# A change to a kernel

A Trainium2 kernel in raw Bass. Each change is traced through the code before it is run; then its result is given, and at the end why.

## The inputs

From the reference program:

~~~python
D_MODEL = 1024
BATCH = 1
SEQ = 1024
DEPTH = 2
DEC_BATCH = 8
DEC_SEQ = 8
PAST_LEN = 2048
PAGE_SIZE = 128
CONV_DIM = D_MODEL // 4
CONV_GROUPS = 4
CONV_W = 3
HG_WIDTH = D_MODEL // 4
HG_HEADS = 4
HG_DK = HG_WIDTH // HG_HEADS
HG_DV = HG_WIDTH // HG_HEADS
HG_CHUNK = 64
ATT_WIDTH = D_MODEL // 2
HEAD_DIM = 64
N_HEADS = ATT_WIDTH // HEAD_DIM
N_KV = 4
KV_WIDTH = N_KV * HEAD_DIM
IDX_HEADS = 8
IDX_DIM = 32
TOPK_MAX = 256
Q_BLOCK = 128
MIX_WIDTH = CONV_DIM + HG_WIDTH + ATT_WIDTH
N_MEM = 256
X_HEADS = 4
X_HEAD_DIM = 128
X_WIDTH = X_HEADS * X_HEAD_DIM
D_FF = 4 * D_MODEL
ROPE_THETA = 10000.0
LN_EPS = 1e-5
DN_ALPHA = (2 * DEPTH) ** 0.25
DN_BETA = (8 * DEPTH) ** -0.25
SPLIT_SIZES = (CONV_DIM, CONV_DIM, CONV_DIM, HG_WIDTH, HG_WIDTH, HG_WIDTH, HG_WIDTH,
               ATT_WIDTH, KV_WIDTH, KV_WIDTH, IDX_HEADS * IDX_DIM, IDX_DIM, IDX_HEADS)
SPLIT_POINTS = tuple(int(s) for s in np.cumsum(SPLIT_SIZES)[:-1])
N_IN = sum(SPLIT_SIZES)
F32 = jnp.float32
~~~

The reference program's inputs, by name, type and shape:

~~~text
x_prompt: float32 [1, 1024, 1024]
x_sample: float32 [8, 8, 1024]
cache_k: float32 [2, 160, 128, 4, 64]
cache_v: float32 [2, 160, 128, 4, 64]
cache_kidx: float32 [2, 160, 128, 32]
state_hgrn: float32 [2, 8, 4, 64, 64]
state_conv: float32 [2, 8, 2, 256]
cache_mem_k: float32 [2, 8, 256, 4, 128]
cache_mem_v: float32 [2, 8, 256, 4, 128]
page_table: int32 [8, 16]
mem_prompt: float32 [1, 256, 1024]
w_in: float32 [2, 1024, 3112]
w_conv: float32 [2, 3, 256]
hg_lb_logits: float32 [2, 256]
hg_norm: float32 [2, 256]
w_out: float32 [2, 1024, 1024]
ln1_g: float32 [2, 1024]
ln1_b: float32 [2, 1024]
w_xq: float32 [2, 1024, 512]
w_xk: float32 [2, 1024, 512]
w_xv: float32 [2, 1024, 512]
w_xo: float32 [2, 512, 1024]
ln2_g: float32 [2, 1024]
ln2_b: float32 [2, 1024]
w_up: float32 [2, 1024, 4096]
w_down: float32 [2, 4096, 1024]
ln3_g: float32 [2, 1024]
ln3_b: float32 [2, 1024]
~~~

## The kernel

This version passes the check below. Parts that the changes do not touch are left out, as marked.

~~~python
from contextlib import ExitStack
import concourse.bass as bass
from concourse import mybir
F32 = mybir.dt.float32
F32R = mybir.dt.float32r
BF16 = mybir.dt.bfloat16
U8 = mybir.dt.uint8
I32 = mybir.dt.int32
ALU = mybir.AluOpType
ACT = mybir.ActivationFunctionType
AX = mybir.AxisListType.X
P = 128
D = 1024
DEPTH = 2
SEQ = 1024
DB, DT = 8, 8
NS = DB * DT
TOK = SEQ + NS
NT = SEQ // P + 1
KC = D // P
PAST, PAGE = 2048, 128
NPG = PAST // PAGE
NPHYS = DB * NPG * 5 // 4
TOPK = 256
HD, NKV, NH = 64, 4, 8
IH, ID = 8, 32
NMEM, XH, XD = 256, 4, 128
DFF = 4 * D
NIN = 3112
LS = PAST + NS
EPS = 1e-5
ALPHA = (2 * DEPTH) ** 0.25
NEG = -1e30
GONE = -3e38
PICKED = -2e38
# ... lines 36 to 56 left out
class Chain:
    def __init__(self, eng, sem):
        self.eng, self.sem, self.n = eng, sem, 0
    def mark(self, ins):
        self.n += 1
        ins.then_inc(self.sem, 1)
    def wait(self):
        self.eng.wait_ge(self.sem, self.n)
# ... lines 65 to 69 left out
def build(nc, i, o):
    ctx = ExitStack()
    with ctx:
# ... lines 73 to 77 left out
        par = ctx.enter_context(nc.sbuf_tensor("par", [P, NPAR], F32))
        small = ctx.enter_context(nc.sbuf_tensor("small", [P, 192], F32))
        pages = ctx.enter_context(nc.sbuf_tensor("pages", [1, DB * NPG], I32))
        ps = ctx.enter_context(nc.psum_tensor("ps", [P, 8 * 512], F32))
        sems, stacks, rest = [], [ctx], {}
        def sem(name):
            s = (stacks[-1]).enter_context(nc.semaphore(name))
            sems.append(s)
            return s
        def at(region, off, *dims):
            n = 1
            for x in dims:
                n *= x
            base = (OFF[region] if isinstance(region, str) else region) + off
            if base < NHEAD:
                v = ar[:, base:base + n]
            else:
                v = rest["f32"][:, base - NHEAD:base - NHEAD + n]
            if len(dims) == 2:
                v = v.rearrange("p (a b) -> p a b", a=dims[0])
            if len(dims) == 3:
                v = v.rearrange("p (a b c) -> p a b c", a=dims[0], b=dims[1])
            if len(dims) == 4:
                v = v.rearrange("p (a b c d) -> p a b c d", a=dims[0], b=dims[1], c=dims[2])
            return v
        def cs(name):
            return cst[:, CST[name][0]:CST[name][1]]
        def bank(n, w=512):
            return ps[:, n * 512:n * 512 + w]
        def tcol(t):
            return slice(t * P, t * P + rows(t))
        ident = cs("ident")
# ... lines 110 to 117 left out
        stat = small[:, 96:192]
        chd, cha, chp = sem("chain_dve"), sem("chain_act"), sem("chain_pool")
        s_c, s_cn, s_x0, s_lb = sem("const_in"), sem("const_narrow_in"), sem("x_in_y"), sem("lb_steps")
        with nc.Block() as block:
# ... lines 122 to 137 left out
                dve.tensor_copy(cst16[:, :], at("X", 0, NCST16))
                dve.tensor_copy(msk[:, :], at("X", NCST16, NMASK))
# ... lines 140 to 152 left out
            def _(act):
                act.wait_ge(s_lb, 17)
                act.wait_ge(chd, 2)
                act.activation(stat[:, 6:10], stat[:, 6:10], ACT.Exp).then_inc(s_lb, 1)
        def clear_all():
            with nc.Block() as block:
                @block.gpsimd
                def _(pool):
                    lo = min(s.num for s in sems)
                    hi = max(s.num for s in sems)
                    pool.sem_clear(range(lo, hi + 1))
        env = dict(nc=nc, i=i, o=o, at=at, cs=cs, bank=bank, tcol=tcol, ps=ps, sem=sem, ident=ident, ident16=ident16,
# ... lines 165 to 167 left out
        with nc.Fori(0, DEPTH) as layer:
            env["layer"] = layer
            with nc.sbuf_tensor("arena_rest", [P, NARENA - NHEAD], F32) as rest["f32"]:
# ... lines 171 to 179 left out
                half = ctx.enter_context(ExitStack())
# ... lines 181 to 183 left out
            with (nc.sbuf_tensor("ffn_raw", [P, FFN_RAW], F32) as rest["f32"],
                  nc.sbuf_tensor("ffn_parts", [P, FFN_PARTS], F32R) as env["parts"]):
                ffn_block(env)
            clear_all()
def chains(e, eng, which):
    c = Chain(eng, {"dve": e["chd"], "act": e["cha"], "pool": e["chp"]}[which])
    c.n = e["counts"][which]
# ... lines 191 to 202 stand in the diff
    jobs, off = [], 0
    for t in range(2, NT - 1):
        jobs.append((off, t, 0, (t + 1) * P))
        off += (t + 1) * P
    jobs += [(off, NT - 1, 0, 1024), (off + 1024, NT - 1, 1024, 1024), (off + 2048, NT - 1, 2048, NS)]
    return jobs, off
def index_block(e):
    nc, i, o, at, bank, tcol, sem, layer = (e[k] for k in ("nc", "i", "o", "at", "bank", "tcol", "sem", "layer"))
    ident, w_idx = e["ident"], e["w_idx"]
    X = at("X", 0, NT, D)
    XT = at("A", 0, KC, TOK)
    wb = at("W", 0, KC, 296)
    kitc = at("W", 4096, 2, PAST)
# ... lines 216 to 224 left out
    S = at("S", 0, 4224 + LS)
    jobs, _ = score_jobs()
    steps = [(j, h) for j in range(len(jobs)) for h in range(IH)]
    s_x = [sem(f"x_tiles{n}") for n in range(3)]
    s_w, s_kit, s_par, s_kid = (sem(n) for n in ("w_index", "cached_kidx", "params", "kidx_out"))
    s_tp, s_ta, s_td = sem("xt_done"), sem("xt_copied_act"), sem("xt_copied_dve")
    s_zp, s_zi, s_ro, s_qp, s_qk = (sem(n) for n in ("zidx_done", "zidx_copied", "roped", "qk_turned", "qk_copied"))
    s_qb, s_qz = sem("sample_q_spread"), sem("sample_q_zeroed")
    s_sp, s_sr, s_sd = sem("score_done"), sem("score_relu"), sem("score_added")
    with nc.Block() as block:
        @block.sync
        def _(sp):
# ... lines 237 to 240 left out
            sp.dma_start(X[0:NS, NT - 1, :], o["y_sample"].rearrange("b t d -> (b t) d")).then_inc(s_x[2], 16)
            sp.dma_start(wb, lay(i["w_in"], layer).rearrange("l (k p) n -> p (l k) n", p=P)[:, :, A_QI:NIN]
# ... lines 243 to 251 stand in the diff
            sp.dma_start(lay(o["kidx_sample"], layer).rearrange("l b t d -> (l b t) d"),
                         kio[0:NS, NT - 1, :]).then_inc(s_kid, 16)
            sp.wait_ge(s_kid, 32)
            sp.wait_ge(s_par, 16)
            sp.wait_ge(s_kit, 16 * DB * NPG)
        @block.tensor
        def _(pe):
# ... lines 259 to 293 left out
            for n, (j, h) in enumerate(steps):
                _, t, k0, w = jobs[j]
# ... lines 296 to 317 left out
        def _(act):
# ... lines 319 to 337 left out
            for n, (j, h) in enumerate(steps):
                _, t, k0, w = jobs[j]
# ... lines 340 to 349 left out
        def _(dve):
# ... lines 351 to 388 left out
            for n, (j, h) in enumerate(steps):
                off, t, k0, w = jobs[j]
# ... lines 391 to 413 left out
def mixer_block(e):
    nc, i, o, at, bank, tcol, sem, layer = (e[k] for k in ("nc", "i", "o", "at", "bank", "tcol", "sem", "layer"))
    ident, par, ps = e["ident"], e["par"], e["ps"]
# ... lines 417 to 419 left out
    kT = at("X", 4 * TOK, 2, TOK)
    V = at("X", 6 * TOK, NT, 256)
    S = at("S", 0, 4224 + LS)
    M16 = at("M", 0, 2304 + LS // 2).bitcast(BF16)
    CH, CB, CC, GQ = (at("C", n * 2 * TOK, 2, TOK) for n in range(4))
    GF, GG = CH, CC
    nU = 2 * (SEQ + 2)
    UP = at("U", 0, 2, SEQ + 2)
# ... lines 428 to 431 left out
    cst0 = par[:, 8:8 + 4 * DB].rearrange("p (c b j) -> p c b j", c=2, b=DB)
    s_wl = [sem(f"w_mix{n}") for n in range(2)]
# ... lines 434 to 443 stand in the diff
        "hg_zeroed", "hg_att", "hg_att_kept", "hg_k_turned", "hg_k_copied", "hg_update", "hg_state", "hg_o", "hg_o_copied"))
    s_vb, s_n1, s_n2, s_n3, s_n4 = (sem(n) for n in ("hg_v_spread", "hg_sq", "hg_sum", "hg_rs", "hg_norm"))
    BB = at("W", 0, 2, TOK)
    QT = at("W", 2 * TOK, 2, TOK)
    KH = at("W", 4 * TOK, 2, TOK)
# ... lines 449 to 456 stand in the diff
    KHT = at("M", 1792, 2, 256)
    lvl = lambda n: e["msk"][:, n * P:(n + 1) * P]
# ... lines 459 to 461 left out
    def products_until(g, n):
        c = 0
        for gg, (ta, tb) in enumerate(HG_GROUPS):
            for nn in range(8):
                for t in range(ta, tb):
                    c += not (t == NT - 1 and nn and LEVELS[nn - 1] >= DT)
                if (gg, nn) == (g, n):
                    return c
    with nc.Block() as block:
        @block.sync
        def _(sp):
            for n, (c0, w) in enumerate(WBLK):
                if n >= 2:
                    if n == 2:
                        sp.wait_ge(s_fp, 4)
                    if n == 3:
                        sp.wait_ge(s_fp, 8)
                    if n == 4:
                        sp.wait_ge(s_up, NT)
                    if n == 5:
                        sp.wait_ge(s_up, 2 * NT)
# ... lines 483 to 485 left out
                if n == 3:
# ... lines 487 to 491 left out
                    sp.dma_start(lay(o["v_prompt"], layer).rearrange("l b (t p) d -> p (l b t) d", p=P),
                                 V[:, 0:NT - 1, :]).then_inc(s_co, 16)
# ... lines 494 to 515 left out
        def _(pe):
# ... lines 517 to 567 left out
            def heads_att(t, lhs, rhs, c0):
                nonlocal na
                R = rows(t)
                if na >= 2:
                    pe.wait_ge(s_ad, na - 1)
                cols = slice(t * P - c0, t * P - c0 + R)
                for h in range(4):
                    c, hh = h // 2, h % 2
                    part = slice(64 * hh, 64 * hh + 64)
                    ins = pe.matmul(bank(2 * (na % 2) + hh)[0:R, c * P:c * P + R], lhs[part, c, cols],
                                    rhs[part, c, cols], start=True, stop=True)
                ins.then_inc(s_ap, 1)
                na += 1
# ... lines 581 to 631 left out
            for g, (ta, tb) in enumerate(HG_GROUPS):
                for n in range(8):
# ... lines 634 to 636 left out
                    else:
                        pe.wait_ge(s_kk, 1)
                        if g == 0:
                            pe.wait_ge(s_hz, 1)
                    for t in range(ta, tb):
# ... lines 642 to 648 stand in the diff
                if g == 0:
                    pe.wait_ge(s_qs, 1)
# ... lines 651 to 661 left out
        def _(act):
# ... lines 663 to 665 left out
            def feat():
                f = nf[0]
                nf[0] += 1
                act.wait_ge(s_fp, f + 1)
                if f == 8:
                    act.wait_ge(s_cu, 1)
                act.copy(dst[f // 2][:, f % 2, :], ps[:, (f % 2) * 1536:(f % 2) * 1536 + TOK]).then_inc(s_fe, 1)
            def turned(n, t, chunks):
                act.wait_ge(s_rp, n + 1)
                src = bank(n % 2, chunks * P).rearrange("p (c s) -> p c s", c=chunks)[:, :, 0:rows(t)]
                if chunks == 2:
                    act.copy(kT[:, :, tcol(t)], src).then_inc(s_re, 1)
                else:
                    act.mul(qT[:, :, tcol(t)], src, HD ** -0.5).then_inc(s_re, 1)
            for _ in range(8):
                feat()
            for n in range(2):
                for t in range(NT):
                    u, R = NT * n + t, rows(t)
                    act.wait_ge(s_up, u + 1)
                    if u >= 2:
                        act.wait_ge(s_rot, u - 1)
                    if n == 0:
                        act.copy(V[0:R, t, :], bank(6 + u % 2)[0:R, 256:512])
                        act.copy(zk[0:R, u % 2, 0:256], bank(6 + u % 2)[0:R, 0:256]).then_inc(s_ue, 1)
                    else:
                        act.copy(zk[0:R, u % 2, :], bank(6 + u % 2)[0:R, :]).then_inc(s_ue, 1)
                    if t >= 2:
                        turned(NT * n + t - 2, t - 2, 2 + 2 * n)
                for t in (NT - 2, NT - 1):
# ... lines 696 to 724 stand in the diff
                    if t >= 2:
                        act.wait_ge(s_pp, t - 1)
                    act.copy(KHT[0:R, t % 2, :], bank(4, 256)[0:R, :]).then_inc(s_ke, 1)
                    act.wait_ge(s_op, t + 1)
                    for hh in range(2):
                        part = slice(64 * hh, 64 * hh + 64)
# ... lines 731 to 736 stand in the diff
            for n in range(2):
                ins = act.activation(E0[:, n, :], ps[:, n * 1536:n * 1536 + TOK], ACT.Identity,
                                     bias=e["eps_t"], scale=1.0 / HD)
                ch.mark(ins)
            ch.wait()
            ch(act.activation(KH, E0, ACT.Ln))
            act.activation(KH, KH, ACT.Exp, scale=-0.5).then_inc(s_n3, 1)
            keep(e, ch, "act")
        @block.gpsimd
        def _(pool):
# ... lines 747 to 750 left out
            pool.wait_ge(s_fe, 6)
# ... lines 752 to 756 left out
            pool.engine_nop().then_inc(s_cu, 1)
            def rotate(n, t, w):
# ... lines 759 to 779 left out
                else:
# ... lines 781 to 793 left out
                    pool.engine_nop().then_inc(s_rot, 1)
# ... lines 795 to 798 left out
            for c in range(2):
                for part in range(3):
                    a = 512 * part
                    if part < 2:
                        dst, src, n = CB[:, c, a:a + 512], lambda j: UP[:, c, a + j:a + j + 512], 512
                    else:
                        dst, src, n = (CB[:, c, SEQ:TOK].rearrange("p (b s) -> p b s", b=DB),
# ... lines 806 to 810 left out
                    ch(pool.tensor_scalar(a1, src(1), w0[:, 1, c:c + 1], None, ALU.mult))
                    ch(pool.tensor_tensor(a0, a0, a1, ALU.add))
                    ch(pool.tensor_scalar(a1, src(2), w0[:, 2, c:c + 1], None, ALU.mult))
# ... lines 814 to 827 stand in the diff
                ch.mark(pool.tensor_scalar(GF[:, c, :], GF[:, c, :], e["oml"][:, c:c + 1], e["lb"][:, c:c + 1],
                                           ALU.mult, ALU.add))
# ... lines 830 to 846 stand in the diff
                    m = LEVELS[n - 1]
                    ww = w if m < DT or g < 2 else 2 * P
# ... lines 849 to 855 stand in the diff
                        ch.mark(pool.tensor_tensor(out[c][:, :, 0, :], ref, b[c][:, :, 0, :], ALU.subtract))
                        ch.mark(pool.tensor_tensor(out[c][:, :, 1, :], b[c][:, :, 1, :], ref, ALU.subtract))
# ... lines 858 to 864 stand in the diff
                    ch.wait()
# ... lines 866 to 875 stand in the diff
                        mult(n)
            for h in range(4):
                if h == 0:
                    pool.wait_ge(s_hin, 16)
                else:
                    pool.wait_ge(s_pp, NT - 1 + h)
                pool.tensor_tensor(VB[0:NS], GI[0:NS, NT - 1, h * HD:(h + 1) * HD].unsqueeze(1).broadcast_to([NS, DB, HD]),
                                   e["cs"]("batch")[0:NS].unsqueeze(2).broadcast_to([NS, DB, HD]), ALU.mult
                                   ).then_inc(s_vb, 1)
            pool.wait_ge(s_oe, NT)
            for c in range(2):
                ch.mark(pool.tensor_scalar(GG[:, c, :], GG[:, c, :], hgn[:, c:c + 1], None, ALU.mult))
            ch.wait()
            pool.wait_ge(s_n1, 1)
            pool.tensor_tensor(YT[:, 2:4, :], YT[:, 2:4, :], GG, ALU.mult).then_inc(s_n4, 1)
            keep(e, ch, "pool")
# ... lines 892 to 914 stand in the diff
            for x in sel[:5]:
# ... lines 916 to 929 stand in the diff
                for n in range(8):
                    m = LEVELS[n - 1] if n else 0
                    for t in range(ta, tb):
# ... lines 933 to 935 left out
                        dve.wait_ge(s_ap, na + 1)
                        if g and n == 0:
                            dve.wait_ge(s_op, t - 2)
                        src = ps[:, 1024 * (na % 2):1024 * (na % 2) + 1024].rearrange("p (b s) -> p b s", b=2)
                        out = att[:, slot(t), :].rearrange("p (b s) -> p b s", b=2)
                        for b in range(2):
                            ins = dve.copy_predicated(
                                out[0:R, b, :].rearrange("p (c s) -> p c s", c=2)[:, :, 0:R],
                                lvl(n)[0:R, 0:R].unsqueeze(1).broadcast_to([R, 2, R]),
# ... lines 945 to 954 stand in the diff
                        if t == 0:
                            dve.wait_ge(s_E, 1)
# ... lines 957 to 980 left out
            ch.wait()
            for c in range(2):
                ch(dve.tensor_tensor(QT[:, c, :], KH[:, c, :], E0[:, c, :], ALU.mult))
                ch(dve.scalar_tensor_tensor(QT[:, c, :], QT[:, c, :], -0.5, KH[:, c, :], ALU.mult, ALU.mult))
# ... lines 985 to 993 stand in the diff
    ident, ident16, ps = e["ident"], e["ident16"], e["ps"]
# ... lines 995 to 1008 stand in the diff
    s_zs, s_zm, s_ze, s_zn, s_zt, s_zp, s_zo = (sem(n) for n in (
        "ss_done", "ss_max", "ss_exp", "ss_scaled", "ss_turned", "ss_pv", "ss_out"))
    s_zt_copied = sem("ss_turned_copied")
    groups, by_step = [], {}
    for n in range(nsteps + 1):
        mine = []
        if n < nsteps:
            for j0 in range(0, n // NH + 1, 4):
                mine.append(("p", n, j0, min(4, n // NH + 1 - j0)))
        if n % NH == 0 and n:
            mine.append(("y", n // NH - 1, 0, 4))
# ... lines 1020 to 1029 stand in the diff
        eng.wait_ge(s_tg, q + 1)
        kind, n, j0, cnt = g
        if kind == "p":
            if n >= 2:
                eng.wait_ge(s_pv, n - 1)
            ins = copy(PT[:, n % 2, j0 * P:(j0 + cnt) * P], bank(4 + q % 2, cnt * P))
        else:
            ins = copy(YT[:, 4:8, tcol(n)], bank(4 + q % 2).rearrange("p (c s) -> p c s", c=4))
        ins.then_inc((s_ga, s_gd)[q % 2], 1)
    with nc.Block() as block:
# ... lines 1040 to 1052 stand in the diff
                t, h = divmod(n, NH)
                W = (t + 1) * P
                kv, g = divmod(h, 2)
# ... lines 1056 to 1067 left out
            for n in range(nsteps + 1):
                if n + 1 < nsteps:
                    scores(n + 1)
                for q, (kind, x, j0, cnt) in by_step[n]:
# ... lines 1072 to 1078 left out
                    else:
                        pe.wait_ge(s_on, x + 1)
# ... lines 1081 to 1084 left out
                if n < nsteps:
                    t, h = divmod(n, NH)
                    if h == 0 and t >= 2:
                        pe.wait_ge(s_on, t - 1)
                    for q, (kind, x, j0, cnt) in by_step[n]:
# ... lines 1090 to 1092 left out
                        for j in range(j0, j0 + cnt):
                            ins = pe.matmul(bank(6 + t % 2)[:, h * HD:(h + 1) * HD], PT[:, n % 2, j * P:(j + 1) * P],
                                            V[:, j, (h // 2) * HD:(h // 2 + 1) * HD],
# ... lines 1096 to 1107 stand in the diff
                    b = min(a + 512, LS)
                    pe.matmul(ps[:, a:b], e["spread"][0:NS, bp, :], M16[0:NS, 4608 + a:4608 + b],
                              start=True, stop=False, skip_group_check=True)
# ... lines 1111 to 1118 stand in the diff
                for g in range(5):
                    cnt = min(4, NPG + 1 - 4 * g)
                    if 5 * bp + g >= 2:
                        pe.wait_ge(s_zt_copied, 5 * bp + g - 1)
                    for k in range(cnt):
                        j = 4 * g + k
                        w = P if j < NPG else NS
                        ins = pe.transpose(bank(5 + (5 * bp + g) % 2)[0:w, k * P:(k + 1) * P],
                                           PS[:, j * P:j * P + w], ident)
# ... lines 1128 to 1145 stand in the diff
                W = (n // NH + 1) * P
                act.wait_ge(s_mx, n + 1)
                if n >= 2:
                    act.wait_ge(s_tg, max(q for q, g in by_step[n - 2] if g[0] == "p") + 1)
                if n % NH == 0 and n >= 2 * NH:
                    act.wait_ge(s_on, n // NH - 1)
# ... lines 1152 to 1162 left out
            for bp in range(DB // 2):
                act.wait_ge(s_zm, bp + 1)
                if bp:
                    act.wait_ge(s_zt, 5 * bp)
                act.activation(PS, ps[:, 0:LS], ACT.Exp, bias=NM[:, 0:1], accum_out=RS[:, 0:1]).then_inc(s_ze, 1)
                for g in range(5):
# ... lines 1169 to 1187 stand in the diff
                for pair in range(2):
                    for g in range(2):
# ... lines 1190 to 1192 left out
            ch.wait()
            dve.engine_nop().then_inc(s_qa, 1)
            def rowmax(n):
                W = (n // NH + 1) * P
# ... lines 1197 to 1202 left out
            for n in range(nsteps + 1):
                if n + 1 < nsteps:
                    rowmax(n + 1)
                if n and n % NH == 0:
# ... lines 1207 to 1214 left out
                    dve.tensor_tensor(yo[:, t % 2, :].rearrange("p (h d) -> p h d", h=NH),
                                      bank(6 + t % 2).rearrange("p (h d) -> p h d", h=NH),
                                      ri.unsqueeze(2).broadcast_to([P, NH, HD]), ALU.mult).then_inc(s_on, 1)
# ... lines 1218 to 1239 stand in the diff
class Norm:
    def __init__(self, e, name, X, lnt):
        self.e, self.X, self.g, self.b = e, X, lnt[:, 0:D], lnt[:, D:2 * D]
        sem = e["sem"]
# ... lines 1244 to 1248 left out
    def load(self, sp, n, layer):
        sp.dma_start(self.g, lay(self.e["i"]["ln"], layer)[:, n, :].broadcast_to([P, D])).then_inc(self.in_, 16)
        sp.dma_start(self.b, lay(self.e["i"]["ln"], layer)[:, n + 1, :].broadcast_to([P, D])).then_inc(self.in_, 16)
    def stats(self, ch, dve, t):
        R, k = rows(t), t % 2
# ... lines 1254 to 1256 left out
        ch.wait()
# ... lines 1258 to 1261 left out
        R, k = rows(t), t % 2
# ... lines 1263 to 1267 left out
        R, k = rows(t), t % 2
# ... lines 1269 to 1277 left out
        R = rows(t)
# ... lines 1279 to 1284 left out
def out_block(e):
    nc, i, o, at, bank, tcol, sem, layer = (e[k] for k in ("nc", "i", "o", "at", "bank", "tcol", "sem", "layer"))
    ident, ps = e["ident"], e["ps"]
    X, YT = at("X", 0, NT, D), at("A", 0, KC, TOK)
# ... lines 1289 to 1403 left out
def cross_block(e):
    nc, i, o, at, bank, tcol, sem, layer = (e[k] for k in ("nc", "i", "o", "at", "bank", "tcol", "sem", "layer"))
    ident, ps = e["ident"], e["ps"]
    X, HT = at("X", 0, NT, D), at("A", 0, KC, TOK)
# ... lines 1408 to 1410 left out
    r0 = 2048 + XH * TOK
# ... lines 1412 to 1618 left out
def ffn_block(e):
    nc, i, o, at, bank, tcol, sem, layer = (e[k] for k in ("nc", "i", "o", "at", "bank", "tcol", "sem", "layer"))
    ps = e["ps"]
    X, HT = at("X", 0, NT, D), at("A", 0, KC, TOK)
# ... lines 1623 to 1814 left out
    for n, half in ((64, 32), (32, 16)):
# ... lines 1816 to 1833 left out
    for bp in range(4):
# ... lines 1835 to 1848 left out
def kernel(**inputs):
# ... lines 1850 to 1856 left out
    par = np.concatenate([chunks(x["w_conv"]).reshape(DEPTH, P, 6), chunks(x["hg_norm"]).reshape(DEPTH, P, 2),
                          np.transpose(x["state_conv"].reshape(DEPTH, DB, 2, 2, P), (0, 4, 3, 1, 2)).reshape(DEPTH, P, 32)],
                         axis=2)
    arrays = {
        "x_prompt": x["x_prompt"], "x_sample": x["x_sample"],
# ... lines 1862 to 1869 stand in the diff
        "memT": x["mem_prompt"][0].T,
        "page_table": x["page_table"].reshape(1, DB * NPG),
# ... lines 1872 to 1878 left out
    ins = {k: nc.dram_tensor("in_" + k, v.shape, mybir.dt.from_np(v.dtype), kind="ExternalInput").ap()
           for k, v in arrays.items()}
# ... lines 1881 to 1886 left out
    kv = lambda a, b, s: a.reshape(DEPTH, b, s, NKV, HD)
# ... lines 1888 to 1891 left out
~~~

## The check

Each version is built for the chip and then run in the instruction-level simulator with its race detector on. The run must end, and the outputs must be finite and agree with the reference within bounds. A version can fail by a data race, a semaphore race, a deadlock, NaN or inf, wrong values, a read of memory that it has not written, or a refusal by the build. The simulator fills memory that was never written with NaN and refuses most reads of bytes that still belong to an earlier tile.

## Change 1, to the kernel above

~~~diff
--- before.py
+++ after.py
@@ -191,12 +191,31 @@
     return c
 def keep(e, c, which):
     e["counts"][which] = c.n
-def for_pages(eng, e, b, load):
-    with eng.Fori(0, NPG // 4) as q:
-        phys = [eng.value_load(e["pages"][0:1, bass.ds(b * NPG + q * 4 + k, 1)], min_val=0, max_val=NPHYS - 1)
-                for k in range(4)]
-        for k in range(4):
-            load(q * 4 + k, bass.ds(e["layer"] * NPHYS + phys[k], 1))
+def selections():
+    jobs, soff = score_jobs()
+    return [(off, w, P, t * (t + 1) // 2 * P) for off, t, _, w in jobs[:6]], (soff, LS, NS, 4608)
+def topk(e, dve, ch):
+    S, M16, top = e["at"]("S", 0, 4224 + LS), e["at"]("M", 0, 2304 + LS // 2).bitcast(BF16), e["stat"][:, 80:88]
+    s_k1, s_k2 = e["s_topk"]
+    def rounds(x, count):
+        off, w, R, _ = x
+        s = S[0:R, off:off + w]
+        for k in range(count):
+            dve.max(top[0:R], s).then_inc(s_k1, 1)
+            dve.wait_ge(s_k1, k + 1)
+            dve.match_replace(s, top[0:R], s, GONE).then_inc(s_k2, 1)
+            dve.wait_ge(s_k2, k + 1)
+        dve.sem_clear(s_k1)
+        dve.sem_clear(s_k2)
+    def mark_picked(x):
+        off, w, R, moff = x
+        ch(dve.tensor_scalar(M16[0:R, moff:moff + w], S[0:R, off:off + w], PICKED, NEG, ALU.is_gt, ALU.mult))
+    return rounds, mark_picked
+def for_pages(eng, e, first, load):
+    phys = [eng.value_load(e["pages"][0:1, first + k:first + k + 1], min_val=0, max_val=NPHYS - 1)
+            for k in range(NPG // 2)]
+    for k in range(NPG // 2):
+        load(k, bass.ds(e["layer"] * NPHYS + phys[k], 1))
 def lay(x, layer):
     return x[bass.ds(layer, 1)]
 def score_jobs():
@@ -243,9 +262,11 @@
                          ).then_inc(s_w, 16)
             sp.dma_start(e["par"][:, :], lay(i["params"], layer).rearrange("l p n -> (l p) n")).then_inc(s_par, 16)
             for b in range(DB):
-                for_pages(sp, e, b, lambda pg, page: sp.dma_start(
-                    kitc[32 * (b % 4):32 * (b % 4) + 32, b // 4, bass.ds(pg * PAGE, PAGE)],
-                    i["kidxT"][page].rearrange("n d s -> (n d) s")).then_inc(s_kit, 16))
+                for half in range(2):
+                    k0 = half * (PAST // 2)
+                    for_pages(sp, e, b * NPG + half * (NPG // 2), lambda pg, page: sp.dma_start(
+                        kitc[32 * (b % 4):32 * (b % 4) + 32, b // 4, k0 + pg * PAGE:k0 + (pg + 1) * PAGE],
+                        i["kidxT"][page].rearrange("n d s -> (n d) s")).then_inc(s_kit, 16))
             sp.wait_ge(s_ro, NT)
             sp.dma_start(lay(o["kidx_prompt"], layer).rearrange("l b (t p) d -> p (l b t) d", p=P),
                          kio[:, 0:NT - 1, :]).then_inc(s_kid, 16)
@@ -434,10 +455,10 @@
     s_fp, s_fe, s_up, s_ue, s_rp, s_re, s_rot = (sem(n) for n in (
         "feat_done", "feat_copied", "tok_done", "tok_copied", "rot_turned", "rot_copied", "rotated"))
     s_krd = [sem(f"k_rows_out{n}") for n in range(2)]
-    s_qs = sem("hg_qk_scaled")
+    s_qs, s_kd, s_tk = sem("hg_qk_scaled"), sem("hg_end_diff"), sem("topk_tiles_done")
     s_cu, s_cv, s_co = (sem(n) for n in ("conv_u", "conv_done", "mix_out"))
     s_hin, s_oa = sem("hg_state_in"), sem("hg_sample_att_o")
-    s_k1, s_k2 = sem("topk_max"), sem("topk_gone")
+    e["s_topk"] = sem("topk_max"), sem("topk_gone")
     s_sg, s_lf, s_kk, s_b, s_D, s_E, s_G = (sem(n) for n in (
         "hg_sigmoid", "hg_logf", "hg_gate", "hg_cumsum", "hg_diff", "hg_exp", "hg_level"))
     s_hz, s_ap, s_ad, s_kp, s_ke, s_pp, s_sv, s_op, s_oe = (sem(n) for n in (
@@ -449,8 +470,8 @@
     S0 = at("W", 6 * TOK, DB, 2, HD)
     VB = at("W", 6 * TOK + 1024, DB, HD)
     E0 = at("A", 4 * TOK, 2, TOK)
-    GL = [at("A", 6 * TOK + 768 * n, 2, 384) for n in range(2)]
-    KK = CB
+    GL = [at("A", 6 * TOK, 2, 384), at("S", 2 * TOK, 2, 384), at("A", 6 * TOK + 768, 2, 384)]
+    KK = at("S", 0, 2, TOK)
     YT = at("A", 0, KC, TOK)
     att = at("U", 0, 4, 512)
     slot = lambda t: t % 3 if t < NT - 1 else 3
@@ -642,7 +663,7 @@
                         if t == NT - 1 and m >= DT:
                             continue
                         if n:
-                            heads_att(t, GL[n % 2], GL[n % 2], ta * P)
+                            heads_att(t, GL[(7 * g + n) % 3], GL[(7 * g + n) % 3], ta * P)
                         else:
                             heads_att(t, KK, GQ, 0)
                 pe.wait_ge(s_ad, na)
@@ -696,29 +717,27 @@
                     turned(NT * n + t, t, 2 + 2 * n)
             feat()
             feat()
+            act.wait_ge(s_fe, 10)
+            act.activation(GF, GF, ACT.Sigmoid).then_inc(s_sg, 1)
             for t in range(NT):
                 u, R = 2 * NT + t, rows(t)
                 act.wait_ge(s_up, u + 1)
                 act.copy(GI[0:R, t, :], bank(6 + u % 2, 256)[0:R, :]).then_inc(s_ue, 1)
+            act.wait_ge(s_kk, 1)
+            act.activation(GF, GF, ACT.Ln).then_inc(s_lf, 1)
             feat()
             feat()
-            act.wait_ge(s_fe, 12)
-            act.activation(GG, GG, ACT.Sigmoid)
-            act.activation(GF, GF, ACT.Sigmoid).then_inc(s_sg, 1)
-            act.wait_ge(s_cv, 2)
-            act.wait_ge(s_kk, 1)
-            act.activation(GF, GF, ACT.Ln).then_inc(s_lf, 1)
             act.wait_ge(s_b, 1)
             act.activation(E0, BB, ACT.Exp).then_inc(s_E, 1)
-            act.wait_ge(s_D, 1)
+            act.wait_ge(s_kd, 1)
             act.activation(KH, KH, ACT.Exp).then_inc(s_E, 1)
-            nt = 0
             for g, (ta, tb) in enumerate(HG_GROUPS):
                 w = min(tb * P, TOK) - ta * P
                 for n in range(1, 8):
                     ww = w if LEVELS[n - 1] < DT or g < 2 else 2 * P
-                    act.wait_ge(s_D, 1 + 7 * g + n)
-                    act.activation(GL[n % 2][:, :, 0:ww], GL[n % 2][:, :, 0:ww], ACT.Exp).then_inc(s_E, 1)
+                    x = GL[(7 * g + n) % 3][:, :, 0:ww]
+                    act.wait_ge(s_D, 7 * g + n)
+                    act.activation(x, x, ACT.Exp).then_inc(s_E, 1)
                 for t in range(ta, tb):
                     R = rows(t)
                     act.wait_ge(s_kp, t + 1)
@@ -731,6 +750,8 @@
                         ins = act.copy(YT[part, 2:4, tcol(t)],
                                        bank(5 + hh, 256)[part].rearrange("p (c s) -> p c s", c=2)[:, :, 0:R])
                     ins.then_inc(s_oe, 1)
+            act.wait_ge(s_fe, 12)
+            act.activation(GG, GG, ACT.Sigmoid)
             act.wait_ge(s_oe, NT)
             act.activation(QT, YT[:, 2:4, :], ACT.Square).then_inc(s_n1, 1)
             act.wait_ge(s_n2, 1)
@@ -814,14 +835,11 @@
                     ch(pool.tensor_tensor(a0, a0, a1, ALU.add))
                     ch(pool.tensor_tensor(dst, dst, a0, ALU.mult))
             pool.engine_nop().then_inc(s_cv, 1)
-            pool.wait_ge(s_fp, 12)
-            pool.wait_ge(s_up, 3 * NT)
-            ch(pool.tensor_copy(YT[:, 0:2, :], CB))
-            pool.engine_nop().then_inc(s_cv, 1)
             pool.wait_ge(s_co, 64)
             ch(pool.memset(st(0), 0.0))
             pool.memset(at("U", 0, 2048), 0.0).then_inc(s_hz, 1)
             pool.wait_ge(s_sg, 1)
+            pool.wait_ge(s_tk, 1)
             ch(pool.tensor_scalar(KK, GF, -1.0, 1.0, ALU.mult, ALU.add))
             for c in range(2):
                 ch.mark(pool.tensor_scalar(KK[:, c, :], KK[:, c, :], e["oml"][:, c:c + 1], None, ALU.mult))
@@ -830,17 +848,6 @@
             ch.wait()
             pool.engine_nop().then_inc(s_kk, 1)
             pool.wait_ge(s_b, 1)
-            for c in range(2):
-                for v, n, m in ((slice(0, SEQ), NT - 1, P), (slice(SEQ, TOK), DB, DT)):
-                    bv = BB[:, c, v].rearrange("p (n m) -> p n m", m=m)
-                    ch.mark(pool.tensor_tensor(KH[:, c, v].rearrange("p (n m) -> p n m", m=m),
-                                               bv[:, :, m - 1:m].broadcast_to([P, n, m]), bv, ALU.subtract))
-            ch.wait()
-            pool.engine_nop().then_inc(s_D, 1)
-            pool.wait_ge(s_E, 2)
-            ch.mark(pool.tensor_tensor(QT, GQ, E0, ALU.mult))
-            ch(pool.tensor_tensor(KH, KK, KH, ALU.mult))
-            pool.engine_nop().then_inc(s_qs, 1)
             for g, (ta, tb) in enumerate(HG_GROUPS):
                 w = min(tb * P, TOK) - ta * P
                 def views(n, x, c0):
@@ -849,7 +856,13 @@
                     return [x[:, c, c0:c0 + ww].rearrange("p (n a m) -> p n a m", a=2, m=m) for c in range(2)]
                 def diff(n):
                     m = LEVELS[n - 1]
-                    out, b = views(n, GL[n % 2], 0), views(n, BB, ta * P)
+                    L = 7 * g + n
+                    if L == 2:
+                        pool.wait_ge(s_fp, 12)
+                        pool.wait_ge(s_up, 3 * NT)
+                    if L > 3:
+                        pool.wait_ge(s_ap, products_until((L - 4) // 7, (L - 4) % 7 + 1))
+                    out, b = views(n, GL[L % 3], 0), views(n, BB, ta * P)
                     for c in range(2):
                         nb = b[c].shape[1]
                         ref = b[c][:, :, 0, m - 1:m].broadcast_to([P, nb, m])
@@ -858,7 +871,7 @@
                     ch.wait()
                     pool.engine_nop().then_inc(s_D, 1)
                 def mult(n):
-                    out, k, q = views(n, GL[n % 2], 0), views(n, KK, ta * P), views(n, GQ, ta * P)
+                    out, k, q = views(n, GL[(7 * g + n) % 3], 0), views(n, KK, ta * P), views(n, GQ, ta * P)
                     for c in range(2):
                         ch.mark(pool.tensor_tensor(out[c][:, :, 0, :], out[c][:, :, 0, :], k[c][:, :, 0, :], ALU.mult))
                         ch.mark(pool.tensor_tensor(out[c][:, :, 1, :], out[c][:, :, 1, :], q[c][:, :, 1, :], ALU.mult))
@@ -866,10 +879,6 @@
                     pool.engine_nop().then_inc(s_G, 1)
                 for n in range(8):
                     if n < 7:
-                        if n >= 2:
-                            pool.wait_ge(s_ap, products_until(g, n - 1))
-                        elif g:
-                            pool.wait_ge(s_ap, products_until(g - 1, 7 - n))
                         diff(n + 1)
                     if n:
                         pool.wait_ge(s_E, 2 + 7 * g + n)
@@ -892,23 +901,8 @@
         @block.vector
         def _(dve):
             ch = chains(e, dve, "dve")
-            jobs, soff = score_jobs()
-            sel = [(off, w, P, t * (t + 1) // 2 * P) for off, t, _, w in jobs[:6]] + [(soff, LS, NS, 4608)]
-            top = e["stat"][:, 0:8]
-            def rounds(x, count):
-                off, w, R, _ = x
-                s = S[0:R, off:off + w]
-                for k in range(count):
-                    dve.max(top[0:R], s).then_inc(s_k1, 1)
-                    dve.wait_ge(s_k1, k + 1)
-                    dve.match_replace(s, top[0:R], s, GONE).then_inc(s_k2, 1)
-                    dve.wait_ge(s_k2, k + 1)
-                dve.sem_clear(s_k1)
-                dve.sem_clear(s_k2)
-            def mark_picked(x):
-                off, w, R, moff = x
-                ch.mark(dve.tensor_scalar(M16[0:R, moff:moff + w], S[0:R, off:off + w], PICKED, NEG,
-                                          ALU.is_gt, ALU.mult))
+            sel, _ = selections()
+            rounds, mark_picked = topk(e, dve, ch)
             ch.mark(dve.tensor_copy(M16[:, 0:P], e["causal"]))
             ch.mark(dve.memset(M16[:, P:2 * P], 0.0))
             ch.mark(dve.tensor_copy(M16[:, 2 * P:3 * P], e["causal"]))
@@ -916,14 +910,23 @@
                 with dve.Fori(0, TOPK // 8 // 4) as _:
                     rounds(x, 4)
                 mark_picked(x)
-            with dve.Fori(0, TOPK // 8 // 8) as _:
-                rounds(sel[6], 4)
+            dve.engine_nop().then_inc(s_tk, 1)
             dve.wait_ge(s_lf, 1)
-            dve.wait_ge(s_fp, 12)
             dve.wait_ge(s_up, 3 * NT)
             for c in range(2):
                 ins = dve.tensor_tensor_scan(BB[:, c, :], e["start16"], GF[:, c, :], 0.0, ALU.mult, ALU.add)
             ins.then_inc(s_b, 1)
+            dve.wait_ge(s_b, 1)
+            dve.wait_ge(s_fp, 12)
+            for c in range(2):
+                for v, n, m in ((slice(0, SEQ), NT - 1, P), (slice(SEQ, TOK), DB, DT)):
+                    bv = BB[:, c, v].rearrange("p (n m) -> p n m", m=m)
+                    ch.mark(dve.tensor_tensor(KH[:, c, v].rearrange("p (n m) -> p n m", m=m),
+                                              bv[:, :, m - 1:m].broadcast_to([P, n, m]), bv, ALU.subtract))
+            ch.wait()
+            dve.engine_nop().then_inc(s_kd, 1)
+            dve.wait_ge(s_cv, 1)
+            ch.mark(dve.tensor_copy(YT[:, 0:2, :], CB))
             na = 0
             dve.wait_ge(s_hz, 1)
             for g, (ta, tb) in enumerate(HG_GROUPS):
@@ -945,10 +948,12 @@
                                 src[0:R, b, 0:256].rearrange("p (c s) -> p c s", c=2)[:, :, 0:R])
                         ins.then_inc(s_ad, 1)
                         na += 1
-                    if g == 0:
-                        rounds(sel[6], TOPK // 8 // 16)
-                    else:
-                        rounds(sel[5], TOPK // 8 // 16)
+                    rounds(sel[5], 1 + (g == 2))
+                    if g == 0 and n == 2:
+                        dve.wait_ge(s_E, 2)
+                        ch.mark(dve.tensor_tensor(QT, GQ, E0, ALU.mult))
+                        ch(dve.tensor_tensor(KH, KK, KH, ALU.mult))
+                        dve.engine_nop().then_inc(s_qs, 1)
                 for t in range(ta, tb):
                     if t < NT - 1:
                         dve.wait_ge(s_pp, t + 1)
@@ -985,9 +990,7 @@
                 ch(dve.scalar_tensor_tensor(QT[:, c, :], QT[:, c, :], 1.5, KH[:, c, :], ALU.add, ALU.mult))
             dve.wait_ge(s_n4, 1)
             ch(dve.tensor_tensor(YT[:, 2:4, :], YT[:, 2:4, :], QT, ALU.mult))
-            for x in sel[5:]:
-                mark_picked(x)
-            ch.wait()
+            mark_picked(sel[5])
             keep(e, ch, "dve")
 def attend_block(e):
     nc, i, o, at, bank, tcol, sem, layer = (e[k] for k in ("nc", "i", "o", "at", "bank", "tcol", "sem", "layer"))
@@ -995,14 +998,15 @@
     qT, kT, V = at("X", 0, 4, TOK), at("X", 4 * TOK, 2, TOK), at("X", 6 * TOK, NT, 256)
     YT = at("A", 0, KC, TOK)
     M16 = at("M", 0, 2304 + LS // 2).bitcast(BF16)
-    KC_ = [at("W", 4096 * n, 2, PAST) for n in range(2)]
-    VC = [at("C", 4096 * n, NPG, 256) for n in range(2)]
+    KV = [[at(*x, NPG // 2, 512) for x in half] for half in (
+        (("W", 0), ("W", 4096)), (("C", 0), ("C", 4096)), (("X", 0), ("S", 0)))]
     Pb, PT = at("S", 0, 2, SEQ), at("S", 2 * SEQ, 2, SEQ)
     PS, PTS = at("S", 4 * SEQ, LS), at("G", 0, NPG + 1, P)
-    yo, QA = at("U", 0, 2, 512), at("U", 1024, DB, 2, 32)
+    yo, QA, YR = at("U", 0, 2, 512), at("U", 1024, DB, 2, 32), at("U", 1536, 256)
     RS, NM, RI = e["stat"][:, 0:16], e["stat"][:, 16:18], e["stat"][:, 24:40]
     nsteps = (NT - 1) * NH
-    s_kc, s_vc = [sem(f"k_cached{n}") for n in range(2)], [sem(f"v_cached{n}") for n in range(2)]
+    s_kv = [sem(f"kv_cached{n}") for n in range(3)]
+    s_zk, s_zv, s_zw = sem("ss_mask"), sem("ss_o_copied"), sem("ss_o_turned")
     s_ss, s_mx, s_ex, s_tg, s_ga, s_gd, s_pv, s_on = (sem(n) for n in (
         "s_done", "s_max", "s_exp", "p_turned", "p_copied_act", "p_copied_dve", "pv_done", "o_scaled"))
     s_qz, s_qa = sem("qa_zeroed"), sem("qa_ready")
@@ -1020,10 +1024,6 @@
         by_step[n] = [(len(groups) + k, g) for k, g in enumerate(mine)]
         groups += mine
     ngp = len(groups)
-    def values_in(eng, b):
-        for_pages(eng, e, b, lambda pg, page: eng.dma_start(
-            VC[b % 2][:, bass.ds(pg, 1), :].rearrange("p a n -> p (a n)"),
-            i["cache_v"][page].rearrange("n s d -> (n s) d")).then_inc(s_vc[b % 2], 16))
     def waits_group(eng, q):
         eng.wait_ge((s_ga, s_gd)[q % 2], q // 2 + 1)
     def copy_group(eng, copy, q, g):
@@ -1040,13 +1040,15 @@
         @block.sync
         def _(sp):
             for b in range(DB):
-                if b >= 2:
-                    sp.wait_ge(s_zs, b // 2)
-                for_pages(sp, e, b, lambda pg, page: sp.dma_start(
-                    KC_[b % 2][:, :, bass.ds(pg * PAGE, PAGE)],
-                    i["kT"][page].rearrange("n (c p) s -> p (n c) s", c=2)).then_inc(s_kc[b % 2], 16))
-                if b < 2:
-                    values_in(sp, b)
+                if b == 2:
+                    sp.wait_ge(s_on, NT - 1)
+                    sp.wait_ge(s_qa, 1)
+                if b >= 3:
+                    sp.wait_ge(s_zp, b - 2)
+                for half in range(2):
+                    for_pages(sp, e, b * NPG + half * (NPG // 2), lambda pg, page: sp.dma_start(
+                        KV[b % 3][half][:, pg, :],
+                        i["kv"][page].rearrange("n p w -> (n p) w")).then_inc(s_kv[b % 3], 16))
         @block.tensor
         def _(pe):
             def scores(n):
@@ -1096,12 +1098,13 @@
                                             start=(j == 0), stop=(j == t))
                     ins.then_inc(s_pv, 1)
             pe.wait_ge(s_qa, 1)
+            pe.wait_ge(s_zk, 1)
             pe.wait_ge(s_ga, (ngp + 1) // 2)
             pe.wait_ge(s_gd, ngp // 2)
             pe.wait_ge(s_on, NT - 1)
             for bp in range(DB // 2):
-                for n in range(2):
-                    pe.wait_ge(s_kc[n], 16 * NPG * (bp + 1))
+                for b in (2 * bp, 2 * bp + 1):
+                    pe.wait_ge(s_kv[b % 3], 16 * NPG * (b // 3 + 1))
                 if bp:
                     pe.wait_ge(s_ze, bp)
                 for a in range(0, LS, 512):
@@ -1111,8 +1114,12 @@
                     for b2 in range(2):
                         for pair in range(2):
                             r0 = 32 * (2 * b2 + pair)
-                            keys = KC_[b2][:, pair, a:b] if a < PAST else kT[:, pair, SEQ:TOK]
-                            ins = pe.matmul(ps[r0:r0 + 32, a:b], QA[:, 2 * bp + b2, pair, :], keys,
+                            keys, out = kT[:, pair, SEQ:TOK], ps[r0:r0 + 32, a:b]
+                            if a < PAST:
+                                j = a // PAGE
+                                keys = KV[(2 * bp + b2) % 3][j // 8][:, j % 8:j % 8 + 4, pair * P:(pair + 1) * P]
+                                out = out.rearrange("p (j s) -> p j s", s=PAGE)
+                            ins = pe.matmul(out, QA[:, 2 * bp + b2, pair, :], keys,
                                             start=False, stop=True, skip_group_check=True)
                 ins.then_inc(s_zs, 1)
                 pe.wait_ge(s_zn, bp + 1)
@@ -1128,18 +1135,20 @@
                     ins.then_inc(s_zt, 1)
                 pe.wait_ge(s_zt_copied, 5 * bp + 5)
                 if bp:
+                    pe.wait_ge(s_zv, bp)
+                for b2 in range(2):
+                    out, cols = bank(7, 256)[64 * b2:64 * b2 + 64, :], slice(64 * b2, 64 * b2 + 64)
+                    for j in range(NPG):
+                        pe.matmul(out, PTS[:, j, cols], KV[(2 * bp + b2) % 3][j // 8][:, j % 8, 256:512],
+                                  start=(j == 0), stop=False)
+                    pe.matmul(out, PTS[0:NS, NPG, cols], V[0:NS, NT - 1, :], start=False, stop=True).then_inc(s_zp, 1)
+                pe.wait_ge(s_zv, bp + 1)
+                if bp:
                     pe.wait_ge(s_zo, bp)
-                for b2 in range(2):
-                    pe.wait_ge(s_vc[b2], 16 * NPG * (bp + 1))
-                    for pair in range(2):
-                        c0 = 32 * (2 * b2 + pair)
-                        for j in range(NPG + 1):
-                            if j < NPG:
-                                lhs, rhs = VC[b2][:, j, pair * P:(pair + 1) * P], PTS[:, j, c0:c0 + 32]
-                            else:
-                                lhs, rhs = V[0:NS, NT - 1, pair * P:(pair + 1) * P], PTS[0:NS, j, c0:c0 + 32]
-                            ins = pe.matmul(bank(7)[:, c0:c0 + 32], lhs, rhs, start=(j == 0), stop=(j == NPG))
-                ins.then_inc(s_zp, 1)
+                for pair in range(2):
+                    ins = pe.transpose(bank(7)[:, 256 + pair * P:256 + (pair + 1) * P], YR[:, pair * P:(pair + 1) * P],
+                                       ident)
+                ins.then_inc(s_zw, 1)
         @block.scalar
         def _(act):
             def exp(n):
@@ -1169,19 +1178,21 @@
                     cnt, w = (4, P) if g < 4 else (1, NS)
                     act.wait_ge(s_zt, 5 * bp + g + 1)
                     if bp and g == 0:
-                        act.wait_ge(s_zp, bp)
+                        act.wait_ge(s_zp, 2 * bp)
                     act.copy(PTS[0:w, 4 * g:4 * g + cnt, :].rearrange("p a b -> p (a b)"),
                              bank(5 + (5 * bp + g) % 2, cnt * P)[0:w]).then_inc(s_zt_copied, 1)
-                if bp < DB // 2 - 1:
-                    act.wait_ge(s_zp, bp + 1)
-                    values_in(act, 2 * bp + 2)
-                    values_in(act, 2 * bp + 3)
+                act.wait_ge(s_zp, 2 * bp + 2)
+                if bp:
+                    act.wait_ge(s_zw, bp)
+                act.copy(YR, bank(7, 256)).then_inc(s_zv, 1)
         @block.gpsimd
         def _(pool):
             pool.memset(at("U", 1024, DB * 64), 0.0).then_inc(s_qz, 1)
         @block.vector
         def _(dve):
             ch = chains(e, dve, "dve")
+            _, samples = selections()
+            rounds, mark_picked = topk(e, dve, ch)
             dve.wait_ge(s_qz, 1)
             for k in range(2):
                 part = slice(64 * k, 64 * k + 64)
@@ -1218,22 +1229,28 @@
                 for q, g in by_step[n]:
                     if q % 2:
                         copy_group(dve, dve.tensor_copy, q, g)
+                if 2 * NH <= n < nsteps and n % 3:
+                    rounds(samples, 1)
+            mark_picked(samples)
+            dve.engine_nop().then_inc(s_zk, 1)
             for bp in range(DB // 2):
                 dve.wait_ge(s_zs, bp + 1)
                 dve.tensor_reduce(NM[:, 0:1], ps[:, 0:LS], AX, ALU.max, negate=True).then_inc(s_zm, 1)
                 dve.wait_ge(s_ze, bp + 1)
                 ch(dve.reciprocal(RI[:, 0:1], RS[:, 0:1]))
                 dve.tensor_scalar(PS, PS, RI[:, 0:1], None, ALU.mult).then_inc(s_zn, 1)
-                dve.wait_ge(s_zp, bp + 1)
+                dve.wait_ge(s_zw, bp + 1)
                 for k in range(2):
                     for g in range(2):
                         for b2 in range(2):
-                            src = bank(7, P)[64 * k:64 * k + 64, 64 * b2:64 * b2 + 64].rearrange(
-                                "p (a x s) -> p a x s", a=2, s=DT)[:, :, 2 * k + g, :]
-                            s0 = SEQ + (2 * bp + b2) * DT
-                            ins = dve.tensor_copy(YT[64 * g:64 * g + 64, 4 + k:8:2, s0:s0 + DT], src)
-                            if (k, g, b2) != (1, 1, 1):
-                                ch.mark(ins)
+                            src = bank(7)[64 * k:64 * k + 64, 256:512].rearrange(
+                                "p (a b q x s) -> p a b q x s", a=2, b=2, q=2, s=DT)
+                            for pair in range(2):
+                                s0 = SEQ + (2 * bp + b2) * DT
+                                ins = dve.tensor_copy(YT[64 * g:64 * g + 64, 4 + 2 * pair + k, s0:s0 + DT],
+                                                      src[:, pair, b2, pair, 2 * k + g, :])
+                                if (k, g, b2, pair) != (1, 1, 1, 1):
+                                    ch.mark(ins)
                 ins.then_inc(s_zo, 1)
             dve.wait_ge(s_zo, DB // 2)
             keep(e, ch, "dve")
@@ -1862,8 +1879,9 @@
         "w_in": x["w_in"], "w_out": x["w_out"], "w_xq": x["w_xq"], "w_xk": x["w_xk"], "w_xv": x["w_xv"],
         "w_xo": x["w_xo"], "w_up": x["w_up"], "w_down": x["w_down"],
         "kidxT": np.swapaxes(x["cache_kidx"].reshape(DEPTH * NPHYS, PAGE, ID), 1, 2),
-        "kT": np.swapaxes(x["cache_k"].reshape(DEPTH * NPHYS, PAGE, NKV * HD), 1, 2),
-        "cache_v": x["cache_v"].reshape(DEPTH * NPHYS, PAGE, NKV * HD),
+        "kv": np.concatenate([
+            np.moveaxis(x["cache_k"].reshape(DEPTH * NPHYS, PAGE, 2, P), 1, 3).swapaxes(1, 2).reshape(DEPTH * NPHYS, P, 256),
+            x["cache_v"].reshape(DEPTH * NPHYS, PAGE, NKV * HD)], axis=2),
         "state_hgrn": x["state_hgrn"],
         "mem_kT": np.transpose(x["cache_mem_k"], (0, 1, 3, 4, 2)),
         "mem_v": x["cache_mem_v"].reshape(DEPTH, DB, NMEM, XH * XD),
~~~

### Trace

1. Hunks in order.
- Adds `selections` and `topk` (`top` moves to `stat[:, 80:88]`); `for_pages` becomes eight unrolled loads per half.
- `kidxT` loads are split into halves on `s_kit`.
- Mixer semaphores: adds `s_kd` and `s_tk`; the top-k pair moves into `e["s_topk"]`.
- `GL` gets three slots (A 6*TOK, S 2*TOK, A 6*TOK+768); `KK` moves from CB to S 0.
- PE picks `GL[(7*g+n) % 3]`.
- Act: the GF sigmoid goes after feature 10, Ln goes before features 11 and 12, KH's Exp waits on `s_kd`, and the GG sigmoid goes to the tail.
- Pool: the YT copy and the KH and QT work leave; `s_tk` is waited; `diff` waits by L.
- DVE takes over that work. `sel[5]` is thinned over the groups, and the sample selection moves to attend.
- Attend: K and V are packed in `KV`, three slots on `s_kv`. PV goes to bank 7 columns 0:256, then YR, then a transpose into columns 256:512, with `s_zv`, `s_zw` and `s_zk`.
- Host: packs `kv`.

2. Page loads. `b * NPG + half * 8 + k` covers 16 pages for each b, and the slice `k0 + pg*PAGE` covers 0..2047. `s_kit` still totals 16*8*16, as the final wait wants. This agrees.

3. Does KK in S damage scores still being selected? The jobs start at 0, 384, 896, 1536, 2304 and 3200, and the samples start at 4224. KK is 0..2175 and GL[1] is 2176..2943, all inside `sel[0..4]`. `mark_picked` waits through `ch(...)`, then DVE raises `s_tk`, and pool waits `s_tk` before KK. `sel[5]` (3200..4223) is clear of both.

4. GL slots. L=1 uses GL[1] in S. L=2 (A 6*TOK+768) first waits `s_fp` 12 and `s_up` 27, so PE has finished with the activations in A. L=3 follows on pool. L=4 waits for the products of level 1, L=5 for level 2, and L=8 (g=1, n=1) calls `products_until(0, 5)`. The three-slot distance holds through L=21. Act waits `s_D` = L, and pool's `mult` waits `s_E` = 2+L, which matches E0, KH and then L exponentials.

5. Does the scan write BB without waiting for `s_fp` 12? BB is W 0..2175. The sync waits pair block 4 with block 2 and block 5 with block 3, which suggests alternating halves of W, but the slot lines are left out. On that reading BB lies in block 4's half, whose last use is covered by `s_up` 27. KH at W 4352 waits `s_fp` 12. Nothing printed shows a fault here.

6. Removed waits around features 11 and 12. Formerly `s_sg` followed `act.wait_ge(s_fe, 12)`, so `s_kk` implied that all feature banks had been copied. Now `s_kk` is awaited by act before its last two `feat()` calls. PE's level 0 shows only `s_kk` and `s_hz` before `heads_att` writes bank 0, while feature 10 (f=10) occupies PSUM columns 0..1087. PE lines 581-631 are left out and may hold an `s_fe` wait, so this stays a possible bank conflict.

7. The GG sigmoid. It used to precede the GF sigmoid, whose `s_sg` pool waits on. It now stands after the group loops:
`act.wait_ge(s_fe, 12)`, `act.activation(GG, GG, ACT.Sigmoid)`, with no increment of its own. The last loop copy has already done `ins.then_inc(s_oe, 1)`, bringing `s_oe` to NT = 9 before the sigmoid is issued.
Pool's tail reads:
`pool.wait_ge(s_oe, NT)`, then `pool.tensor_scalar(GG[:, c, :], GG[:, c, :], hgn[:, c:c + 1], ...)`.
Does another wait order them? Pool's waits just before it are `s_hin`, which a load on sync raises, and `s_pp` up to NT+2, which PE raises; its earlier `s_E` waits count only exponentials that act issues ahead of the sigmoid. `pool.wait_ge(s_n1, 1)` comes only after the two GG multiplies and `ch.wait()`. The Square that raises `s_n1` follows the sigmoid on act, so it would be late enough for the final YT multiply, but not for these. `s_sg` now says only that GF is done.
So when the ninth `s_oe` lands, act reads and writes C 4*TOK..6*TOK while pool reads and writes the same bytes. The Trainium skill's big-picture page says engines run in parallel and are ordered only through semaphores; no semaphore stands between these two. It is a write-write and read-write race on every schedule. If pool went first, the product would be sigmoid(g*w) in place of sigmoid(g)*w.

8. Could a deadlock come earlier? Act waits `s_kk` before features 11 and 12. Pool needs `s_sg` (raised), `s_tk` (DVE, with no dependence on those features) and `s_co` 64. The output stores come from sync, whose printed waits stop at `s_up` 2*NT before block 5. DVE waits `s_lf`, then `s_fp` 12. `s_kd` comes from DVE after `s_b`; E0 also needs only `s_b`. No cycle shows.

9. DVE's additions. The YT 0:2 copy waits `s_cv` 1, with A already free through `s_fp` 12 and `s_up` 27. The QT and KH products wait `s_E` 2 after level 2 of group 0, and PE needs `s_qs` only after level 7. Rounds on `sel[5]` are 8+8+16 = 32, which equals 256/8.

10. Attend selection. n from 16 to 63 with n % 3 nonzero gives 48-16 = 32 rounds. Pb and PT are S 0..4095 and the samples 4224..6335. PS overlaps the samples, but `s_zk` gates PE, so `s_zs`, `s_zm` and the Exp into PS come after `mark_picked`.

11. KV slots. Slot 2 covers X 0..4095 (qT) and S 0..4095; b=2 waits `s_on` 8 and `s_qa`, so both are finished. kT at X 4352 is untouched. b=3 waits `s_zp` 1, b=7 waits `s_zp` 5, and PE waits 16*16*(b//3+1). PE increments `s_zp` once per b after its last V read, and its key reads precede that.

12. Bank 7. PE's PV for bp waits `s_zv` bp, and its transposes wait `s_zv` bp+1 and `s_zo` bp. DVE reads after `s_zw` bp+1. Act's YR write waits `s_zw` bp, the earlier transposes' completion. These pairs are ordered.

13. Ranking. Step 6 would be met earlier, but it rests on hidden PE lines. Step 7 is certain from printed lines, sits in layer 0's mixer before attend, and falls under the same kind. The forecast is that the race detector stops this version on an unordered access, with GG between ScalarE and GpSimd the certain one.

Verdict before the run: it fails with a data race (chance of passing: 4 in 100).

### Result

The version failed with a data race.

~~~text
RaceCondition: Single-core race (core 0)
READ(arena_rest) without proper synchronization with prior op WRITE(arena_rest) which is Activation instruction #228, but this READ is only synchronized with Activation instructions through #227.
Prior Instruction I-4946 : ACT Activation wait:S[feat_copied]>=12 out=[dt.float32@arena_rest_set+22240:[[31108, 128], [1, 2176]]] in=[dt.float32@arena_rest_set+22240:[[31108, 128], [1, 2176]], 0, 1, 0] func=ActivationFunctionType.Sigmoid 
Current Instruction I-5538 :  PL TensorScalarPtr wait:S[hg_o_copied]>=9 out=[dt.float32@arena_rest_set+22240:[[31108, 128], [1, 1088]]] in=[dt.float32@arena_rest_set+22240:[[31108, 128], [1, 1088]], dt.float32@par_set+6:[[40, 128], [1, 1]]] op0=AluOpType.mult reverse0=False op1=AluOpType.bypass reverse1=False apply_transpose=False is_tensor_scalar_addr=False is_scalar_tensor_tensor=False is_tensor_tensor_scan=False negate_second_output=False  update:S[chain_pool]++1
~~~

## Trying a fix

Step 7 found this fault: I-4946 is the GG sigmoid, Activation #228, and I-5538 is Pool's first GG multiply, whose `hg_o_copied` count of 9 covers Activation only through #227. The sigmoid can be given its own completion count, awaited by Pool; `s_sg` reaching 2 can supply it.

~~~diff
--- before.py
+++ after.py
@@ -752,5 +752,5 @@
                     ins.then_inc(s_oe, 1)
             act.wait_ge(s_fe, 12)
-            act.activation(GG, GG, ACT.Sigmoid)
+            act.activation(GG, GG, ACT.Sigmoid).then_inc(s_sg, 1)
             act.wait_ge(s_oe, NT)
             act.activation(QT, YT[:, 2:4, :], ACT.Square).then_inc(s_n1, 1)
@@ -893,4 +893,5 @@
                                    ).then_inc(s_vb, 1)
             pool.wait_ge(s_oe, NT)
+            pool.wait_ge(s_sg, 2)
             for c in range(2):
                 ch.mark(pool.tensor_scalar(GG[:, c, :], GG[:, c, :], hgn[:, c:c + 1], None, ALU.mult))
~~~

The second `s_sg` increment comes when the GG sigmoid completes, so Pool's multiplies follow it. It also follows the first increment on ScalarE, so the earlier wait for 1 stays sound. ScalarE needs nothing from Pool's tail before it, so no cycle arises, and `clear_all` resets the count. What remains is a fault hidden later, in the reworked attend block with its three `KV` slots and shared bank 7; the printed counts there agree. Chance of passing: 85 in 100.

The patched version passed the check.

The run confirms that the race on `GG` is gone and that no later race, deadlock or wrong value shows in the simulator; the patched version was not run on a chip. The patch cures the fault. It keeps the Sigmoid late, as the change wanted, and holds Pool's `GG` multiplies only until that Sigmoid completes. The old `s_oe` wait stays.

## Why change 1 failed

The rule is the message's, and the Trainium skill's big-picture page agrees: engines run in parallel and are ordered only through semaphores. A wait covers the other engine only up to the instruction whose increment it counts.

Before the change the GG Sigmoid stood ahead of the GF one on the same engine. The latter's `s_sg`, awaited by Pool, covered both.

A chip would be exposed too. Pool can multiply values before or while the Sigmoid rewrites them, giving sigmoid(g·w), or losing one of the two writes; not run.

The trace in hindsight. The forecast was right. Step 7 decided it and holds, including why `s_oe`, `s_pp` and the later `s_n1` do not order the pair. Step 6's doubt about `feat()` and `heads_att` on bank 0 rested on PE lines left out. The patched version keeps those printed lines and the detector accepted it, so the doubt is settled for the simulator, with the ordering line unseen. Step 5 guessed at the W slots from the sync waits, and step 8 took the `s_co` stores from partly hidden sync lines. The pass reports neither a race nor a deadlock there. On a chip these stay not run.

To carry over. When an instruction without its own increment is moved on its engine, find which later increment used to vouch for it. Then check that every later instruction on another engine that depends on it or overwrites its bytes is still ordered, directly or through other waits, after an increment at or after its new place.
